# A change to a kernel

A Trainium2 kernel in raw Bass. Each change is traced through the code before it is run; then its result is given, and at the end why.

## The inputs

From the reference program:

~~~python
D_MODEL = 1024
BATCH = 1
SEQ = 256
DEPTH = 1
N_META = 16
BLOCK = 128
PAD_FRONT = BLOCK - N_META
N_HEADS = 8
QK_NOPE = 64
QK_ROPE = 32
V_DIM = 64
Q_LORA = 256
KV_LORA = 128
ROPE_THETA = 10000.0
ATTN_SCALE = (QK_NOPE + QK_ROPE) ** -0.5
ATTN_WIDTH = N_HEADS * V_DIM
CONV_DIM = 512
CONV_GROUPS = 8
CONV_W = 3
MIX_WIDTH = ATTN_WIDTH + CONV_DIM
IN_COLS = Q_LORA + KV_LORA + QK_ROPE + 3 * CONV_DIM
SPLITS = [Q_LORA, Q_LORA + KV_LORA, Q_LORA + KV_LORA + QK_ROPE,
          Q_LORA + KV_LORA + QK_ROPE + CONV_DIM, Q_LORA + KV_LORA + QK_ROPE + 2 * CONV_DIM]
N_GROUPS = 4
EXPERTS_PER_GROUP = 8
N_EXPERTS = N_GROUPS * EXPERTS_PER_GROUP
TOP_K = 2
D_FF = 256
EPS = 1e-6
NEG_INF = -1e30
POOL_WIDTH = 512
POOL_WINDOWS = (2, 4, 8, 16)
N_POOL_GROUPS = len(POOL_WINDOWS)
POOL_GROUP = POOL_WIDTH // N_POOL_GROUPS
N_Q_HEADS = 8
N_KV_HEADS = 2
HEAD_DIM = 64
Q_GROUP = N_Q_HEADS // N_KV_HEADS
Q_WIDTH = N_Q_HEADS * HEAD_DIM
KV_WIDTH = N_KV_HEADS * HEAD_DIM
def setup_inputs(seed=0):
    out = dict(first_inputs(seed))
    for name, value in second_inputs(seed + 1).items():
        if name != "x":
            out[name + "_2"] = value
    return out
def setup_inputs(seed=0):
    import zlib
    import numpy as np
    out = dict(_drawn_inputs(seed))
    spreads = {}
    factors = {'b_group_router': 4.423,
     'b_expert_router': 2.716,
     'norm_mix_2': 3.51,
     'pool_scale_2': 4.219,
     'sink_2': 64.0,
     'norm_ffn_2': 8.0}
    for name, (base, spread) in spreads.items():
        noise = np.random.default_rng([zlib.crc32(name.encode()), seed]).standard_normal(out[name].shape)
        drawn = base * np.exp(spread * noise) if base else spread * noise
        out[name] = __import__('jax').numpy.asarray(drawn.astype(out[name].dtype))
    for name, factor in factors.items():
        out[name] = (out[name] * factor).astype(out[name].dtype)
    return out
~~~

## The kernel

This version passes the check below. Parts that the changes do not touch are left out, as marked.

~~~python
from contextlib import ExitStack
import concourse.bass as bass
from concourse import mybir
F32 = mybir.dt.float32
F32R = mybir.dt.float32r
I32 = mybir.dt.int32
ALU = mybir.AluOpType
ACT = mybir.ActivationFunctionType
AX = mybir.AxisListType
P = 128
D = 1024
DT = D // P
TOK = 256
NT = TOK // P
# ... lines 15 to 26 left out
GROUPS, PER_GROUP, EXPERTS, FF = 4, 8, 32, 256
# ... lines 28 to 77 left out
V_GMIX = 0
V_GQ = V_GMIX + DT
# ... lines 80 to 82 left out
V_GCONV = V_GATT + CT
V_GFFN = V_GCONV + CT
V_GMIX2 = V_GFFN + DT
V_GFFN2 = V_GMIX2 + DT
V_PSC = V_GFFN2 + DT
# ... lines 88 to 98 left out
def two_blocks(nc, x, meta, consts, small, gains, positions, stream, out):
    ctx = ExitStack()
    with ctx:
# ... lines 102 to 107 left out
        h = sb("h", [P, NT, D])
        cst = sb("cst", [P, CN])
        vec = sb("vec", [P, VN])
        gain = sb("gain", [P, D])
# ... lines 112 to 120 left out
        xh = halved(single, NT, D)
        xl = halved(single[:, NT * D:2 * NT * D], NT, D)
        sel = halved(single[:, 2 * SLOT:], NT, PER_GROUP * CAP)
        selT = halved(single[:, 5 * SLOT // 2:], PAIRS, TOK)
        yh = single[:, 3 * SLOT:3 * SLOT + D]
        yl = single[:, 3 * SLOT + D:4 * SLOT]
# ... lines 127 to 152 left out
        xn = cut(NT + 1, D)
# ... lines 154 to 172 left out
        meta_raw = mrg.rearrange("p a b -> p (a b)")[0:META, 0:D]
# ... lines 174 to 177 left out
        gmix = work[:, cmix_at:cmix_at + NT * D].rearrange("p (a b) -> p a b", b=D)
        mix = work[:, cmix_at - NT * D:cmix_at].rearrange("p (a b) -> p a b", b=D)
# ... lines 180 to 182 left out
        mixb = xg.rearrange("p a b -> p (a b)").rearrange("p (a b) -> p a b", b=D)
        late = cst[:, C_DIST:C_QS]
        route = late.rearrange("p (a b) -> p a b", b=NT * EXPERTS)
# ... lines 186 to 198 left out
        xn2 = cut(NT, D)
        squares_at = top[0]
        at_hi, at_lo = cut(CT, TOK, dt=F32R), cut(CT, TOK, dt=F32R)
        squares = work[:, squares_at:squares_at + NT * D].rearrange("p (a b) -> p a b", b=D)
# ... lines 203 to 226 left out
        ssa, msa, rsa = scol(2), scol(2), scol(2)
        ssb, msb, rsb = scol(2), scol(2), scol(2)
        ssc, msc, rsc = scol(2), scol(2), scol(2)
        ssd, msd, rsd = scol(2), scol(2), scol(2)
        ssc2, msc2, ssd2, msd2 = scol(2), scol(2), scol(2), scol(2)
        sse, mse, rse = scol(2), scol(2), scol(2)
        ssf, msf, rsf = scol(2), scol(2), scol(2)
        ssf2, msf2 = ssc2, msc2
        sse2, mse2 = ssd2, msd2
        nsink = scol(HEADS)
        esink = scol(16)
        posf = scol(3)
        rs_sq, conv_scale = scol(3), scol(4)
        x_in, x1_in, out_st = sem("x_in"), sem("x1_in"), sem("out_st")
        const_in, const2_in, gain_in = sem("const_in"), sem("const2_in"), sem("gain_in")
        full = [sem(f"slot_full{i}") for i in range(SLOTS)]
        full2 = [sem(f"slot2_full{i}") for i in range(SLOTS)]
        used, split_used = sem("slots_used"), sem("split_used")
# ... lines 245 to 251 stand in the diff
            yp_ps yp_sb s2_ps nm2_done e2_done p2_done pt2_ps pt2_sb o2_ps o2_sb sig_done br_ps br_sb
            mg_done h3_ps h3_done f_ps fsg_done fh_sum fh_high fh_done facc_ps whi_done wlo_done o2_low yp_low mg_sum mg_high att_low cm_ps cm_sb sqs_done h4_done hg_done y_done""".split()
        s = {n: sem(n) for n in names}
        def is_aside(n):
            return ASIDE_AT <= n < ASIDE_END or AGAIN_AT <= n < AGAIN_END
        def aside_number(n):
            return n - ASIDE_AT - 1 if n < ASIDE_END else n - AGAIN_AT
        def ring_number(n):
            return n if n < ASIDE_AT else n - ASIDE if n < AGAIN_AT else n - ASIDE - AGAIN
        def ring_entry(r):
            return r if r < ASIDE_AT else r + ASIDE if r + ASIDE < AGAIN_AT else r + ASIDE + AGAIN
        def home(n):
            if not is_aside(n):
                return ring[:, ring_number(n) % SLOTS, :]
            i = aside_number(n)
            if i < 0:
                return yields[:]
            if i in (5, 6):
# ... lines 270 to 287 left out
        def split_columns(k, half):
            return slice(half * D, 4 * ZA if k < 2 and half else (half + 1) * D)
# ... lines 290 to 292 left out
        def split_high_half(act, k, half):
# ... lines 294 to 299 left out
            act.activation(w_hi[k % HIGHS][:, a], ring[:, place, a], ACT.Copy).then_inc(s["whi_done"], 1)
        def split_low_half(dve, k, half):
# ... lines 302 to 304 left out
            dve.tensor_tensor(ring_r[:, place, a], ring[:, place, a], w_hi[k % HIGHS][:, a].bitcast(F32), ALU.subtract
# ... lines 306 to 330 left out
        def attention_out(act, hp):
            act.wait_ge(s["o_ps"], 4 * (hp + 1))
            act.activation(mrg_hi[:, hp, :], ps[:, 6 + hp % 2, 0:TOK], ACT.Copy, scale=vec[:, V_GATT + hp:V_GATT + hp + 1])
            act.activation(sq[:, hp, :], ps[:, 6 + hp % 2, 0:TOK], ACT.Square).then_inc(s["sq_done"], 1)
        def attention_low(dve, hp):
            dve.wait_ge(s["sq_done"], CT + hp + 1)
            dve.scalar_tensor_tensor(mrg_lo[:, hp, :], ps[:, 6 + hp % 2, 0:TOK], vec[:, V_GATT + hp:V_GATT + hp + 1],
                                     mrg_hi[:, hp, :].bitcast(F32), ALU.mult, ALU.subtract).then_inc(s["att_low"], 1)
        def attention2_out(act, hp):
            act.wait_ge(s["o2_ps"], 4 * (hp + 1))
            act.activation(at_hi[:, hp, :], ps[:, 6 + hp % 2, 0:TOK], ACT.Copy).then_inc(s["o2_sb"], 1)
        def attention2_low(dve, hp):
            dve.wait_ge(s["o2_sb"], hp + 1)
            dve.tensor_tensor(at_lo[:, hp, :], ps[:, 6 + hp % 2, 0:TOK], at_hi[:, hp, :].bitcast(F32), ALU.subtract
# ... lines 345 to 365 left out
        def _(sp):
            sp.dma_start(cst[:, 0:C_FIRST], consts[:, 0:C_FIRST]).then_inc(const_in, 16)
            sp.dma_start(h[:, 0, :], x[0:P, :]).then_inc(x_in, 16)
            sp.dma_start(h[:, 1, :], x[P:TOK, :]).then_inc(x1_in, 16)
            sp.dma_start(vec[:, 0:V_RB], small[:, 0:V_RB]).then_inc(const_in, 16)
            for n in range(2):
                sp.dma_start(ring[:, n, 0:4 * ZA], stream[n][:, 0:4 * ZA]).then_inc(full[n], 16)
            sp.dma_start(vec[:, V_RB:], small[:, V_RB:]).then_inc(const2_in, 16)
# ... lines 374 to 376 left out
            for n in order:
                if is_aside(n):
                    if n >= AGAIN_AT:
                        sp.wait_ge(used, aside[1] + n - AGAIN_AT + 1)
                    if n == aside[1]:
                        sp.wait_ge(s["o_ps"], 2 * HEADS)
                        sp.wait_ge(s["convg_done"], CT)
                    if n == aside[6]:
                        sp.wait_ge(s["mix_ps"], 2 * NT)
                    if n == aside[8]:
                        sp.wait_ge(s["h1_done"], 2 * NT)
                    sp.dma_start(home(n), stream[entry_at(n)]).then_inc(x1_in if n == aside[0] else full2[aside_number(n)], 16)
                    continue
                gone = ring_entry(ring_number(n) - SLOTS)
                if 0 <= gone < Q_SLOT:
                    sp.wait_ge(split_used, gone + 1)
                elif Q_SLOT + 2 <= gone < SPLIT1 + 2:
                    sp.wait_ge(split_used, gone - 2 + 1)
                elif gone >= 0:
                    sp.wait_ge(used, gone + 1)
                sp.dma_start(home(n), stream[entry_at(n)]).then_inc(full[ring_number(n) % SLOTS], 16)
            sp.wait_ge(s["rounds_done"], 1)
            rounds = sp.value_load(rounds_i[0:1, 0:1], min_val=1, max_val=ROUNDS)
            with sp.Fori(LOOPED, rounds * GROUPS) as it:
                g = sp.snap(it % GROUPS)
                for k in range(MOE_GROUP):
                    n = B1 + LOOPED * MOE_GROUP + k
                    sp.wait_ge(used, it * MOE_GROUP + (B1 + k - SLOTS + 1))
                    sp.dma_start(home(n), stream[bass.ds(g * MOE_GROUP + B1 + k, 1)].rearrange("a p f -> p (a f)")
                                 ).then_inc(full[ring_number(n) % SLOTS], 16)
            sp.dma_start(gain[:], gains[:, 1, :]).then_inc(gain_in, 16)
            for n in range(B2 + FFN_SLOTS):
                if n < SLOTS:
                    sp.wait_ge(used, rounds * (GROUPS * MOE_GROUP) + (B1 + n - SLOTS + 1))
                else:
# ... lines 412 to 422 stand in the diff
            act.dma_start(meta_raw, meta).then_inc(x_in, 16)
            act.dma_start(pos_i[:], positions).then_inc(const_in, 16)
            act.wait_ge(s["init"], 1)
            act.activation(conv_scale[:, 0:1], conv_scale[:, 0:1], ACT.Copy)
            act.wait_ge(const_in, 48)
            for t in range(DT):
                act.wait_ge(s["turn_ps"], t + 1)
                act.activation(x_hi[:, t, :], ps[:, t, 0:COLS], ACT.Copy,
                               scale=vec[:, V_GMIX + t:V_GMIX + t + 1]).then_inc(s["turn_act"], 1)
                if t % 4 == 3:
                    split_high_half(act, 0, t // 4)
            split_high(act, 1)
            act.wait_ge(x_in, 32)
            act.activation(xn[0:META, 0, :], meta_raw, ACT.Square, accum_out=ssx[0:META, 0:1])
            act.activation(xn[:, 1, :], h[:, 0, :], ACT.Square, accum_out=ssx[:, 1:2])
            act.wait_ge(x1_in, 16)
            act.activation(xn[:, 2, :], h[:, 1, :], ACT.Square, accum_out=ssx[:, 2:3]).then_inc(s["ss_done"], 1)
            split_high(act, 2)
            split_high(act, 3)
            act.wait_ge(s["rs_done"], 1)
            for i, m, _ in TILES:
                act.wait_ge(s["z_ps"], i + 1)
                rs = rsx[0:m, i:i + 1]
                act.activation(xn[0:m, i, 0:KVL], ps[0:m, i, QL:QL + KVL], ACT.Square, scale=rs, accum_out=ssz[0:m, i:i + 1])
                if i:
                    act.activation(xn[0:m, i, KVL:KVL + QL], ps[0:m, i, 0:QL], ACT.Square, scale=rs,
                                   accum_out=ssz[0:m, 2 + i:3 + i])
                q0 = 0 if i else QL
                act.activation(zt[0:m, i, q0:ZA], ps[0:m, i, q0:ZA], ACT.Copy, scale=rs).then_inc(s["z_sb"], 1)
            act.wait_ge(s["z_ps"], 4)
            act.activation(rs_row, ps[:, 6, 0:COLS], ACT.Copy).then_inc(s["z_sb"], 1)
# ... lines 454 to 458 left out
            def conv_gate(m):
# ... lines 460 to 462 left out
                act.activation(gct[:, m % 2, 0:TOK + 2], ps[:, conv_bank(m, 0), 0:TOK + 2], ACT.Copy).then_inc(s["gc_sb"], 1)
# ... lines 464 to 470 left out
            for f in range(QL // P):
                act.activation(cqT[:, f, :], ps[:, 1, f * TOK:(f + 1) * TOK], ACT.Copy,
                               scale=vec[:, V_GQ + f:V_GQ + f + 1]).then_inc(s["c_sb"], 1)
            act.wait_ge(s["t3_ps"], 2)
            act.activation(ckvT, ps[:, 2, 0:COLS], ACT.Copy, scale=vec[:, V_GKV:V_GKV + 1]).then_inc(s["c_sb"], 1)
            act.wait_ge(s["t3_ps"], 3)
            act.activation(kT[NOPE:QKD, :, :], ps[NOPE:QKD, 0, 0:COLS].unsqueeze(1).to_broadcast([ROPE, HEADS, COLS]),
                           ACT.Copy).then_inc(s["kr_sb"], 1)
# ... lines 479 to 481 left out
            for i in range(NT):
                act.wait_ge(s["q_ps"], i + 1)
                act.activation(qtok[:, i, :], two_banks(4 + 2 * i)[:, 0:HEADS * QKD], ACT.Copy).then_inc(s["q_sb"], 1)
            act.wait_ge(s["pad_done"], 1)
            for i, m in enumerate((P, P, META)):
                act.wait_ge(s["v_ps"], i + 1)
                act.activation(v1[0:m, i, :].rearrange("p (a j b) -> p a j b", j=3, b=VD)[:, :, 0:3:2, :],
                               ps[0:m, 4 + i, :].rearrange("p (a j b) -> p a j b", j=2, b=VD), ACT.Copy
                               ).then_inc(s["v_sb"], 1)
            for hp in range(0, HEADS // 2, 2):
                act.wait_ge(s["qt_ps"], hp + 1)
                act.activation(qT[0:QKD, 2 * hp:2 * hp + 2, :], ps[0:QKD, qt_bank(hp), :].rearrange("p (a b) -> p a b", b=TOK),
                               ACT.Copy).then_inc(s["qt_act"], 1)
            split_high(act, 7)
            def beside(u):
# ... lines 497 to 507 left out
                if u == 7:
                    act.wait_ge(s["conv_ps"], 3 * CT)
                    conv_square(3)
                    for m in range(CT):
                        act.activation(mrg_hi[:, CT + m, :], mrg[:, m, :], ACT.Copy,
                                       scale=vec[:, V_GCONV + m:V_GCONV + m + 1]).then_inc(s["mrg_high"], 1)
# ... lines 514 to 520 left out
            for u in range(2 * HEADS + 1):
                if u < 2 * HEADS:
                    nk = META + P if u % 2 == 0 else COLS
                    act.wait_ge(s["nm_done"], u + 1)
                    act.activation(pm1[:, u % 3, 0:nk], pm1[:, u % 3, 0:nk], ACT.Exp, bias=nmx[:, u:u + 1], scale=-1.0,
                                   accum_out=psum_[:, u:u + 1]).then_inc(s["e_done"], 1)
                if u:
# ... lines 528 to 532 left out
                    act.activation(pt1[:, w % 2, 0:full_k], ps[:, 3 + w % 2, 0:full_k], ACT.Copy)
                    act.activation(pt1[0:META, w % 2, full_k:full_k + P], ps[0:META, 3 + w % 2, full_k:full_k + P],
                                   ACT.Copy).then_inc(s["pt_sb"], 1)
                    if FILL <= w < FILL + 4 * NT and (w - FILL) % 2:
                        j = (w - FILL) // 2
                        act.wait_ge(s["cm_ps"], j + 1)
                        act.activation(cmix[:, j, :], ps[:, share_bank(j), :], ACT.Copy).then_inc(s["cm_sb"], 1)
                beside(u)
            attention_out(act, CT - 1)
            for i in range(NT):
                act.wait_ge(s["mix_done"], 2 * i + 2)
                act.activation(two_banks(2 * i), mix[:, i, :], ACT.Square, accum_out=ssa[:, i:i + 1]).then_inc(s["ss_done"], 1)
            for t in range(DT):
                act.wait_ge(s["turn_ps"], 8 + 2 * (t // 4 + 1))
                act.activation(tT[:, t, 0:P], ps[:, 4 + t // 4, (t % 4) * P:(t % 4 + 1) * P], ACT.Copy,
                               scale=vec[:, V_GFFN + t:V_GFFN + t + 1]).then_inc(s["turn_act"], 1)
            act.wait_ge(s["turn_act"], 8 + DT)
            for i in range(NT):
                act.wait_ge(s["h1_done"], 2 * i + 2)
                act.activation(two_banks(4 - 2 * i), h[:, i, :], ACT.Square, accum_out=ssb[:, i:i + 1]).then_inc(s["ss_done"], 1)
            for i in range(NT):
                act.wait_ge(s["rs_done"], 3 + i + 1)
# ... lines 555 to 562 stand in the diff
                    act.activation(sg_s[:, i, :], ps[:, 3, i * FF:(i + 1) * FF], ACT.Silu, scale=rsb[:, i:i + 1]
                                   ).then_inc(s["ssg_done"], 1)
            def column_half(n):
                return slice(n * 512, (n + 1) * 512)
            def sum_squares(n):
                for i in range(NT):
                    act.wait_ge(s["moe_done"], 1 + n * (i + 1))
                    act.activation(xn2[:, i, column_half(n)], ps[:, 2 * i + n, :], ACT.Square, accum_out=(ssc, ssc2)[n][:, i:i + 1]
                                   ).then_inc(s["ss_done"], 1)
            def moe_group(it, first=False, ending=False):
                for t in (0, 1, 4, 5):
                    act.wait_ge(s["xg_ps"], it * (DT // 2) + (t // 2 + 1))
                    act.activation(xg[:, t, :], ps[:, gather_bank(t), (t % 2) * TOK:(t % 2 + 1) * TOK], ACT.Copy,
                                   scale=vec[:, V_GFFN + t:V_GFFN + t + 1]).then_inc(s["xg_act"], 1)
                if first:
                    act.wait_ge(s["rounds_done"], 1)
                    shared_silu()
                for p in range(PAIRS):
# ... lines 581 to 583 left out
                    act.activation(hid, ps[:, 5, 0:FF].rearrange("p (a b) -> p a b", b=P), ACT.Copy
                                   ).then_inc(s["hid_done"], 1)
                    for n in range(2):
                        act.wait_ge(s["y_ps"], it * (2 * PAIRS) + (2 * p + n + 1))
                        act.activation(yh[:, n * 512:(n + 1) * 512], ps[:, 6 + n, :], ACT.Copy,
                                       scale=wsl[:, p:p + 1]).then_inc(s["yh_done"], 1)
# ... lines 590 to 597 left out
            def row_squares(i):
                for n, sums in enumerate((ssd, ssd2)):
                    act.wait_ge(s["h2_done"], 2 * i + n + 1)
                    act.activation(xn2[:, i, column_half(n)], h[:, i, column_half(n)], ACT.Square, accum_out=sums[:, i:i + 1]
# ... lines 602 to 607 left out
            for t in range(DT):
                act.wait_ge(s["turn_ps"], 16 + t + 1)
                act.activation(u_hi[:, t, :], ps[:, t, 0:TOK], ACT.Copy,
                               scale=vec[:, V_GMIX2 + t:V_GMIX2 + t + 1]).then_inc(s["turn_act"], 1)
# ... lines 612 to 616 left out
            act.activation(row2, ps[:, 7, 0:TOK], ACT.Copy).then_inc(s["z2_sb"], 1)
# ... lines 618 to 622 left out
            for c in range(2):
                rows = slice((1 - c) * HD, (2 - c) * HD)
                last = act.activation(k2T[rows, c + 1, :], ps[rows, 1, 0:TOK], ACT.Copy)
            last.then_inc(s["k2_sb"], 1)
            def values_out():
                act.wait_ge(s["v2_ps"], 1)
                for i in range(NT):
                    for j in (0, 2):
                        last = act.activation(v2[:, i, :].rearrange("p (a j b) -> p a j b", j=3, b=HD)[:, :, j, :],
                                              ps[:, 6, i * P:(i + 1) * P].rearrange("p (a b) -> p a b", b=HD), ACT.Copy,
                                              scale=rsd[:, i:i + 1])
                last.then_inc(s["v2_sb"], 1)
            for u in range(2 * HEADS + 1):
                if u < 2 * HEADS:
                    hd = u // 2
                    act.wait_ge(s["nm2_done"], u + 1)
                    act.activation(pm2[:, u % 3, :], pm2[:, u % 3, :], ACT.Exp, bias=nmx[:, u:u + 1], scale=-1.0,
                                   accum_out=psum_[:, u:u + 1])
                    act.activation(esink[:, u:u + 1], vec[:, V_SINK + hd:V_SINK + hd + 1], ACT.Exp,
                                   bias=nmx[:, u:u + 1]).then_inc(s["e2_done"], 1)
                if u:
                    w = u - 1
                    act.wait_ge(s["pt2_ps"], w + 1)
                    act.activation(pt2[:, w % 2, :], ps[:, 4 + w % 2, 0:TOK], ACT.Copy).then_inc(s["pt2_sb"], 1)
# ... lines 647 to 654 left out
            for m in range(4):
                act.wait_ge(s["yp_ps"], m + 1)
                act.activation(yp_hi[:, m, :], ps[:, (4, 5, 0, 1)[m], 0:TOK], ACT.Copy,
                               scale=vec[:, V_PSC + m:V_PSC + m + 1]).then_inc(s["yp_sb"], 1)
# ... lines 659 to 661 left out
            for m in range(DT):
# ... lines 663 to 665 left out
                act.activation(mg_hi[:, m, :], gate[:, m, 0:TOK], ACT.Copy).then_inc(s["mg_high"], 1)
            for n in range(19, B2 + 2):
                split_high(act, SPLIT1 + n)
            def row_squares3(i):
                for n, sums in enumerate((sse, sse2)):
                    act.wait_ge(s["h3_done"], 2 * i + n + 1)
                    act.activation(squares[:, i, column_half(n)], h[:, i, column_half(n)], ACT.Square,
                                   accum_out=sums[:, i:i + 1]).then_inc(s["ss_done"], 1)
            row_squares3(0)
            for t in range(DT):
                act.wait_ge(s["turn_ps"], 24 + t + 1)
                act.activation(u_hi[:, t, :], ps[:, turned_bank(t), 0:TOK], ACT.Copy,
                               scale=vec[:, V_GFFN2 + t:V_GFFN2 + t + 1]).then_inc(s["turn_act"], 1)
# ... lines 679 to 684 left out
            for m in range(F2T):
                act.wait_ge(s["f_ps"], m + 1)
                act.activation(fpart[:, m % 2, :].rearrange("p (a b) -> p a b", b=TOK), ffn_banks(m)[:, :, TOK:2 * TOK], ACT.Copy
                               ).then_inc(s["fsg_done"], 1)
                if m == 0:
                    act.wait_ge(s["z2_ps"], 6)
                    act.activation(row2, ps[:, 3, 0:TOK], ACT.Copy).then_inc(s["z2_sb"], 1)
                share_high(m, 0)
                act.wait_ge(s["fh_sum"], 3 * m + 2)
                act.activation(fsg[:, m % 4, :], fsum[:, m % 2, 0:TOK], ACT.Silu).then_inc(s["fsg_done"], 1)
                share_high(m, 1)
                act.wait_ge(s["fh_sum"], 3 * m + 3)
                act.activation(fh_hi[:, m % 4, :], fh[:, m % 4, :], ACT.Copy).then_inc(s["fh_high"], 1)
                share_high(m, 2)
            def last_squares(i, n):
                act.wait_ge(s["h4_done"], 2 * i + n + 1)
                act.activation(ps[:, 2 * i + n, :], h[:, i, column_half(n)], ACT.Square, accum_out=(ssf, ssf2)[n][:, i:i + 1]
                               ).then_inc(s["ss_done"], 1)
            def result(i, n):
# ... lines 704 to 716 stand in the diff
            def rstd(ss, ms, rs, n, done):
                pool.tensor_scalar(ms, ss, 1.0 / n, EPS, ALU.mult, ALU.add).then_inc(s["pool_step"], 1)
                steps[0] += 1
                pool.wait_ge(s["pool_step"], steps[0])
                power(ms, rs).then_inc(done, 1)
            def power(ms, rs):
                return pool.tensor_tensor(rs, ms, cst[:, C_NHALF:C_NHALF + 1].to_broadcast([P, rs.shape[1]]), ALU.pow)
            for a, value in ((kT[QKD:P, :, :], 0.0), (ones_s, 1.0), (qT[QKD:P, :, :], 0.0)):
                pool.memset(a, value).then_inc(s["pool_step"], 1)
                steps[0] += 1
                pool.wait_ge(s["pool_step"], steps[0])
            pool.memset(v1, 0.0).then_inc(s["pad_done"], 1)
            pool.wait_ge(s["pad_done"], 1)
            pool.wait_ge(const_in, 48)
            pool.wait_ge(s["ss_done"], 1)
            rstd(ssx, msx, rsx, D, s["rs_done"])
            pool.wait_ge(s["z_sb"], 3)
            pool.tensor_scalar(msz[:, 0:3], ssz[:, 0:3], 1.0 / KVL, EPS, ALU.mult, ALU.add).then_inc(s["pool_step"], 1)
# ... lines 735 to 760 left out
            power(msm, rsm).then_inc(s["rsm_done"], 1)
            for k, (ss, ms, rs) in enumerate(((ssa, msa, rsa), (ssb, msb, rsb))):
                for i in range(NT):
                    pool.wait_ge(s["ss_done"], 1 + NT * k + i + 1)
                    rstd(ss[:, i:i + 1], ms[:, i:i + 1], rs[:, i:i + 1], D, s["rs_done"])
# ... lines 766 to 768 left out
            def half_mean(count, ss, ms):
                pool.wait_ge(s["ss_done"], count)
                pool.tensor_scalar(ms, ss, 1.0 / D, EPS, ALU.mult, ALU.add).then_inc(s["pool_step"], 1)
                steps[0] += 1
            def rstd_halves(count, ss, ms, ms2, rs):
                pool.wait_ge(s["ss_done"], count)
                pool.wait_ge(s["pool_step"], steps[0])
                pool.tensor_scalar(ms2, ss, 1.0 / D, ms, ALU.mult, ALU.add).then_inc(s["pool_step"], 1)
# ... lines 777 to 787 left out
            for c, w in enumerate(POOL_WINDOWS):
# ... lines 789 to 803 left out
                pool.tensor_tensor(dp[:, c, :], dp[:, c, :], zp[:, c, PAD:PAD + TOK], ALU.subtract).then_inc(s["dp_done"], 1)
# ... lines 805 to 808 left out
            for i in range(NT):
                a = slice(i, i + 1)
                half_mean(17 + 2 * i + 1, ssf[:, a], msf[:, a])
                rstd_halves(17 + 2 * i + 2, ssf2[:, a], msf[:, a], msf2[:, a], rsf[:, a])
        @block.vector
        def _(dve):
# ... lines 815 to 825 left out
            for t in range(DT):
                dve.wait_ge(s["turn_act"], t + 1)
                dve.scalar_tensor_tensor(x_lo[:, t, :], ps[:, t, 0:COLS], vec[:, V_GMIX + t:V_GMIX + t + 1],
                                         x_hi[:, t, :].bitcast(F32), ALU.mult, ALU.subtract).then_inc(s["turn_dve"], 1)
# ... lines 830 to 858 left out
            def rope(x1, x2, cos, sin, o1, o2, temps):
# ... lines 860 to 864 left out
                dve.tensor_tensor(o1, a, b, ALU.subtract)
# ... lines 866 to 922 left out
            def beside(u):
# ... lines 924 to 938 left out
                if u == 8:
                    for m in range(CT):
                        dve.wait_ge(s["mrg_high"], m + 1)
                        dve.scalar_tensor_tensor(mrg_lo[:, CT + m, :], mrg[:, m, :], vec[:, V_GCONV + m:V_GCONV + m + 1],
                                                 mrg_hi[:, CT + m, :].bitcast(F32), ALU.mult, ALU.subtract
# ... lines 944 to 967 left out
            dve.wait_ge(s["rsm_done"], 1)
# ... lines 969 to 971 left out
            def mixed(i):
                for n in range(2):
                    j = 2 * i + n
                    dve.wait_ge(s["mix_ps"], j + 1)
                    dve.wait_ge(s["cms_done"], j + 1)
                    dve.scalar_tensor_tensor(mix[:, i, n * 512:(n + 1) * 512], ps[:, j, :], rsm[:, 2 * i:2 * i + 1],
                                             cmix[:, j, :], ALU.mult, ALU.add).then_inc(s["mix_done"], 1)
            def with_gain(i):
                dve.wait_ge(s["mix_done"], 2 * i + 2)
                dve.tensor_tensor(gmix[:, i, :], mix[:, i, :], gain[:], ALU.mult).then_inc(s["gmix_done"], 1)
            def added(i):
                dve.wait_ge(s["rs_done"], 1 + i + 1)
                dve.wait_ge(s["gmix_done"], i + 1)
                for n in range(2):
                    a = slice(n * 512, (n + 1) * 512)
                    dve.scalar_tensor_tensor(h[:, i, a], gmix[:, i, a], rsa[:, i:i + 1], h[:, i, a], ALU.mult, ALU.add
                                             ).then_inc(s["h1_done"], 1)
# ... lines 989 to 1001 left out
            def rt_(k, w):
                a = route[:, k, 0:NT * w]
                return a if w == 1 else halves(a, w)
            def wide(a, w):
                return a.unsqueeze(2).to_broadcast([P, NT, w])
            def first_max(x, k, w):
                link(dve.tensor_reduce(rt_(k, 1), x, AX.X, ALU.max))
                for i in range(NT):
                    last = dve.scalar_tensor_tensor(rt_(k + 2, w)[:, i, :], x[:, i, :], rt_(k, 1)[:, i:i + 1],
                                                    cst[:, C_DESC:C_DESC + w], ALU.is_equal, ALU.mult)
                link(last)
                link(dve.tensor_reduce(rt_(k + 3, 1), rt_(k + 2, w), AX.X, ALU.max))
                link(dve.tensor_tensor(rt_(k + 4, w), rt_(k + 2, w), wide(rt_(k + 3, 1), w), ALU.is_equal))
                return rt_(k, 1), rt_(k + 4, w)
            W = GROUPS + EXPERTS
            for i in range(NT):
                dve.wait_ge(s["lg_ps"], i + 1)
                dve.wait_ge(s["rs_done"], 3 + i + 1)
                last = dve.scalar_tensor_tensor(logit[:, i, :], ps[:, i, 0:W], rsb[:, i:i + 1], vec[:, V_RB:V_RB + W],
                                                ALU.mult, ALU.add)
            link(last)
            gl, el = logit[:, :, 0:GROUPS], logit[:, :, GROUPS:W]
            gmax, group = first_max(gl, 2, GROUPS)
            dve.tensor_tensor(rt_(1, GROUPS), gl, wide(gmax, GROUPS), ALU.subtract).then_inc(s["route_a"], 1)
            link(dve.tensor_scalar(rt_(7, GROUPS), group, BIG, -BIG, ALU.mult, ALU.add))
            em = rt_(8, EXPERTS)
            link(dve.tensor_tensor(em.rearrange("p a (b c) -> p a b c", c=PER_GROUP),
                                   el.rearrange("p a (b c) -> p a b c", c=PER_GROUP),
                                   rt_(7, GROUPS).unsqueeze(3).to_broadcast([P, NT, GROUPS, PER_GROUP]), ALU.add))
# ... lines 1031 to 1037 stand in the diff
                dve.scalar_tensor_tensor(xl[:, i, :], h[:, i, :], rsb[:, i:i + 1], xh[:, i, :].bitcast(F32),
                                         ALU.mult, ALU.subtract).then_inc(s["xl_done"], 1)
            dve.wait_ge(s["chosen_done"], 1)
            link(dve.tensor_scalar(rankp[:, :, 0:EXPERTS], chosen, -1e4, 1e4, ALU.mult, ALU.add))
            low_rows(0)
            dve.wait_ge(s["rank_ps"], 1)
            link(dve.tensor_tensor(rankp[:, :, 0:EXPERTS], rankp[:, :, 0:EXPERTS], halves(ps[:, 2, 0:NT * EXPERTS], EXPERTS),
                                   ALU.add))
# ... lines 1046 to 1052 stand in the diff
                link(dve.tensor_tensor(rt_(11, 1), rt_(10, 1), rt_(12, 1), ALU.mult))
                link(dve.tensor_tensor(comb, h1, wide(rt_(10, 1), EXPERTS), ALU.mult))
                link(dve.tensor_tensor(rt_(9, EXPERTS), h2, wide(rt_(11, 1), EXPERTS), ALU.mult))
                link(dve.tensor_tensor(comb, comb, rt_(9, EXPERTS), ALU.add))
                link(dve.tensor_reduce(cnt[:, 0:1], ps[:, 2, NT * EXPERTS:(NT + 1) * EXPERTS], AX.X, ALU.max))
                link(dve.tensor_scalar(cnt[:, 1:2], cnt[:, 0:1], 1.0 / CAP, 0.5 - 0.5 / CAP, ALU.mult, ALU.add))
                link(dve.tensor_scalar(cnt[:, 2:3], cnt[:, 1:2], ROUND_MAGIC, None, ALU.add))
                link(dve.tensor_scalar(cnt[:, 3:4], cnt[:, 2:3], -ROUND_MAGIC, None, ALU.add))
                link(dve.tensor_scalar(cnt[:, 4:5], cnt[:, 3:4], 1.0, None, ALU.max))
                link(dve.tensor_scalar(cnt[:, 5:6], cnt[:, 4:5], float(GROUPS), -1.0, ALU.mult, ALU.add))
                dve.tensor_copy(rounds_i[:], cnt[:, 4:6]).then_inc(s["rounds_done"], 1)
            def select(ranks):
                for i in range(NT):
                    last = dve.tensor_tensor(
                        halves(sel[:, i, :], CAP), ranks[:, i, :].unsqueeze(2).to_broadcast([P, PER_GROUP, CAP]),
                        cst[:, C_IOTA:C_IOTA + CAP].unsqueeze(1).to_broadcast([P, PER_GROUP, CAP]), ALU.is_equal)
                last.then_inc(s["sel_done"], 1)
                return last
# ... lines 1071 to 1078 left out
            def shared_rows():
                dve.wait_ge(s["hst_ps"], 1)
                dve.tensor_copy(hs, halves(ps[:, 5, :], TOK)).then_inc(s["hst_sb"], 1)
            def column_half(n):
                return slice(n * 512, (n + 1) * 512)
            def with_moe_gain(i, n):
                dve.wait_ge(s["ss_done"], 6 + 2 * n + i)
                a = column_half(n)
                dve.tensor_tensor(mixb[:, i, a], ps[:, 2 * i + n, :], gain[:, a], ALU.mult).then_inc(s["gmoe_done"], 1)
            def moe_group(it, ranks=None, ahead=None, first=False, shared=False, ending=False):
# ... lines 1089 to 1102 left out
                for p in range(PAIRS):
# ... lines 1104 to 1116 left out
                    for n in range(2):
                        dve.wait_ge(s["yh_done"], it * (2 * PAIRS) + (2 * p + n + 1))
                        dve.scalar_tensor_tensor(yl[:, n * 512:(n + 1) * 512], ps[:, 6 + n, :], wsl[:, p:p + 1],
                                                 yh[:, n * 512:(n + 1) * 512].bitcast(F32), ALU.mult, ALU.subtract
# ... lines 1121 to 1139 left out
            for i in range(NT):
                dve.wait_ge(s["rs_done"], 5 + i + 1)
                dve.wait_ge(s["gmoe_done"], 3 + i)
                for n in range(2):
                    a = column_half(n)
                    dve.scalar_tensor_tensor(h[:, i, a], mixb[:, i, a], rsc[:, i:i + 1], h[:, i, a], ALU.mult, ALU.add
                                             ).then_inc(s["h2_done"], 1)
            for t in range(DT):
                dve.wait_ge(s["turn_act"], 16 + t + 1)
                dve.scalar_tensor_tensor(u_lo[:, t, :], ps[:, t, 0:TOK], vec[:, V_GMIX2 + t:V_GMIX2 + t + 1],
                                         u_hi[:, t, :].bitcast(F32), ALU.mult, ALU.subtract).then_inc(s["turn_dve"], 1)
# ... lines 1151 to 1202 left out
            for m in range(4):
                dve.wait_ge(s["yp_sb"], m + 1)
                dve.scalar_tensor_tensor(yp_lo[:, m, :], ps[:, (4, 5, 0, 1)[m], 0:TOK], vec[:, V_PSC + m:V_PSC + m + 1],
                                         yp_hi[:, m, :].bitcast(F32), ALU.mult, ALU.subtract).then_inc(s["yp_low"], 1)
            for m in range(DT):
# ... lines 1208 to 1216 left out
                dve.tensor_tensor(mg_lo[:, m, :], gate[:, m, 0:TOK], mg_hi[:, m, :].bitcast(F32), ALU.subtract
# ... lines 1218 to 1220 left out
            for i in range(NT):
                for n in range(2):
                    a = column_half(n)
                    dve.wait_ge(s["h3_ps"], 2 * i + n + 1)
                    dve.tensor_tensor(h[:, i, a], h[:, i, a], ps[:, 6 * i + n, :], ALU.add).then_inc(s["h3_done"], 1)
            for t in range(DT):
                dve.wait_ge(s["turn_act"], 24 + t + 1)
                dve.scalar_tensor_tensor(u_lo[:, t, :], ps[:, turned_bank(t), 0:TOK], vec[:, V_GFFN2 + t:V_GFFN2 + t + 1],
                                         u_hi[:, t, :].bitcast(F32), ALU.mult, ALU.subtract).then_inc(s["turn_dve"], 1)
# ... lines 1230 to 1238 left out
            for m in range(F2T):
# ... lines 1240 to 1245 left out
                dve.tensor_tensor(fsum[:, m % 2, 0:TOK], fsum[:, m % 2, 0:TOK], row2, ALU.mult).then_inc(s["fh_sum"], 1)
                share_low(m, 0)
                dve.wait_ge(s["fsg_done"], 2 * m + 2)
                dve.tensor_tensor(fh[:, m % 4, :], fsg[:, m % 4, :], fsum[:, m % 2, TOK:2 * TOK], ALU.mult
                                  ).then_inc(s["fh_sum"], 1)
                share_low(m, 1)
                dve.wait_ge(s["fh_high"], m + 1)
                dve.tensor_tensor(fh_lo[:, m % 4, :], fh[:, m % 4, :], fh_hi[:, m % 4, :].bitcast(F32), ALU.subtract
                                  ).then_inc(s["fh_done"], 1)
                share_low(m, 2)
            dve.wait_ge(gain_in, 48)
            for i in range(NT):
                for n in range(2):
                    a = column_half(n)
                    dve.wait_ge(s["facc_ps"], 2 * i + n + 1)
                    dve.scalar_tensor_tensor(h[:, i, a], ps[:, 2 * i + n, :], rse[:, i:i + 1], h[:, i, a], ALU.mult, ALU.add
                                             ).then_inc(s["h4_done"], 1)
                    dve.wait_ge(s["h4_done"], 2 * i + n + 1)
# ... lines 1264 to 1270 stand in the diff
                return pe.matmul(o, lhsT, rhs, start=start, stop=stop, **kw)
            def turn(o, a, rows=P):
                return pe.transpose(o, a, ident[0:rows, 0:rows])
            def split_ready(k, half):
                pe.wait_ge(s["wlo_done"], 2 * k + half + 1)
            def triple(o, stat_hl, mov_hl, first, last_k):
                (ah, al), (bh, bl) = stat_hl, mov_hl
                begin = mm(o, ah, bh, first, False, skip_group_check=True)
                mm(o, ah, bl, False, False, skip_group_check=True)
                return begin, mm(o, al, bh, False, last_k, skip_group_check=True)
            def chunk(o, k, half, acts, frees=0, turned_from=None, bank=0):
                split_ready(k, half)
                for t in range(DT):
                    if turned_from is not None:
                        pe.wait_ge(s["turn_dve"], turned_from + max(t, bank) + 1)
                    c = half * D + t * P
                    begin, last = triple(o, [w[:, c:c + P] for w in split_pair(k)], [a[:, t] for a in acts],
                                         t == 0, t == DT - 1)
# ... lines 1289 to 1321 left out
            for t in range(2, DT):
                split_ready(t // 4, (t % 4) * ZA // D if t % 4 < 2 else 1)
# ... lines 1324 to 1429 left out
            def conv_share(j, m):
# ... lines 1431 to 1435 left out
                c = (m % 2) * D + n * 512
# ... lines 1437 to 1463 left out
            def mix_share(m, pieces):
                split_ready(10 + m // 2, m % 2)
                pe.wait_ge(s["att_low"], m + 1)
                for j in pieces:
                    i, n = j // 2, j % 2
                    c = (m % 2) * D + n * 512
                    begin, last = triple(ps[:, j, :], [x[:, m, i * P:(i + 1) * P] for x in (mrg_hi, mrg_lo)],
                                         [w[:, c:c + 512] for w in split_pair(10 + m // 2)], m == 0, m == CT - 1)
                    if m == CT - 1:
                        last.then_inc(s["mix_ps"], 1)
# ... lines 1474 to 1487 left out
            for i in range(NT):
                idle_products(ps[:, 7, :], w_hi[2][:, 0:P], w_hi[2][:, 0:512], 0 if i else 6)
                for t in range(DT):
                    if t % 4 == 0:
                        pe.wait_ge(s["h1_done"], 2 * i + t // 4 + 1)
# ... lines 1493 to 1509 left out
                last.then_inc(s["lg_ps"], 1)
# ... lines 1511 to 1534 left out
            def shared_turned():
# ... lines 1536 to 1539 left out
                last.then_inc(s["hst_ps"], 1)
            def shared_down():
                slot_ready(pe, SH_DOWN_AT)
                pe.wait_ge(s["hst_sb"], 1)
                for i in range(NT):
                    for n in range(2):
                        for f in range(2):
                            last = mm(ps[:, 2 * i + n, :], hs[:, f, i * P:(i + 1) * P],
                                      home(SH_DOWN_AT)[:, f * D + n * 512:f * D + (n + 1) * 512], False, False,
# ... lines 1549 to 1551 left out
            def moe_group(it, g, moe_slot, freed, first=False, shared=False, ending=False):
# ... lines 1553 to 1558 left out
                if first:
                    pe.wait_ge(s["xh_done"], NT)
                def gather(chunks):
# ... lines 1562 to 1565 left out
                    if first and 0 in chunks:
                        pe.wait_ge(s["xl_done"], NT)
# ... lines 1568 to 1696 left out
            for t in range(DT):
                pe.wait_ge(s["turn_dve"], 10 + t + 1)
                for c, t in [(0, 0)] if t == 0 else [(0, 1), (1, 0), (1, 1)] if t == 1 else [(0, t), (1, t)]:
                    w = w_hi[SPLIT1 % HIGHS][:, c * D + t * P:c * D + (t + 1) * P]
                    mm(ps[:, c, 0:TOK], w, u_hi[:, t, :], t == 0, False, skip_group_check=True)
                    mm(ps[:, c, 0:TOK], w, u_lo[:, t, :], False, False, skip_group_check=True)
            for c in range(2):
                split_ready(SPLIT1, c)
                for t in range(DT):
                    last = mm(ps[:, c, 0:TOK], split_pair(SPLIT1)[1][:, c * D + t * P:c * D + (t + 1) * P], u_hi[:, t, :],
# ... lines 1707 to 1721 left out
            def values(i):
                for t in range(DT):
                    begin, last = triple(ps[:, 6, i * P:(i + 1) * P], [u[:, t, i * P:(i + 1) * P] for u in (u_hi, u_lo)],
                                         [w[:, D + t * P:D + (t + 1) * P] for w in split_pair(SPLIT1 + 4)], t == 0, t == DT - 1)
# ... lines 1726 to 1788 left out
            for m in range(DT):
# ... lines 1790 to 1793 left out
                for b, src in ((0, (yp_hi, yp_lo)), (1, (at_hi, at_lo))):
                    for k in range(4):
                        c = (m % 2) * D + (4 * b + k) * P
# ... lines 1797 to 1802 left out
            for k in range(DT):
# ... lines 1804 to 1806 left out
                for q in range(2 * NT):
                    i, nn = q // 2, q % 2
                    c = (k % 2) * D + nn * 512
# ... lines 1810 to 1823 left out
            def ffn_gate_up(m):
# ... lines 1825 to 1828 left out
                for b in range(2):
# ... lines 1830 to 1836 left out
                    for t in range(DT):
                        if m == b == 0:
                            pe.wait_ge(s["turn_dve"], 18 + max(t, 1) + 1)
                        c = b * D + t * P
# ... lines 1841 to 1847 left out
            def ffn_down(i2):
# ... lines 1849 to 1855 left out
                for k, (m, q) in enumerate(steps):
# ... lines 1857 to 1859 left out
                    c = (m % 2) * D + nn * 512
# ... lines 1861 to 1898 left out
def packed(inputs):
# ... lines 1900 to 1906 left out
    route = np.concatenate([np.asarray(inputs["w_group_router"])[0], np.asarray(inputs["w_expert_router"])[0]], 1)
    route = route.reshape(DT, P, -1).transpose(1, 0, 2).reshape(P, -1)
    maps = np.asarray(inputs["w_pool_group_2"])[0].transpose(1, 0, 2).reshape(P, -1)
    small = np.concatenate([
# ... lines 1911 to 1913 left out
        over(inputs["b_group_router"]), over(inputs["b_expert_router"]), over(inputs["sink_2"]), route, maps], 1)
# ... lines 1915 to 1917 left out
def weight_stream(inputs):
# ... lines 1919 to 1934 left out
    put(wi[0:D // 2, 0:ZA])
    put(wi[D // 2:D, 0:ZA])
# ... lines 1937 to 1979 left out
def kernel(**inputs):
# ... lines 1981 to 1996 left out
    out = nc.dram_tensor("out_dram", (TOK, D), F32, kind="ExternalOutput").ap()
    two_blocks(nc, *args, out)
    r = run_bass_kernel_spmd(nc, [{f"{n}_dram": a for n, a in arrays.items()}], core_ids=[0])
    return r.results[0]["out_dram"].reshape(1, TOK, D)
~~~

## The check

Each version is built for the chip and then run in the instruction-level simulator with its race detector on. The run must end, and the outputs must be finite and agree with the reference within bounds. A version can fail by a data race, a semaphore race, a deadlock, NaN or inf, wrong values, a read of memory that it has not written, or a refusal by the build. The simulator fills memory that was never written with NaN and refuses most reads of bytes that still belong to an earlier tile. The race detector takes semaphore waits and drains, with what follows from them, as order. Queue order serves between TensorE's matmuls and transposes, except in the row-tile case below; on another engine it does not order a compute instruction's write after an earlier compute instruction's read, whatever the distance. It also counts as data races, when nothing orders them, two engines on one PSUM bank and 32-partition quadrant, reads included; two matmuls from different row tiles of one tiling mode into one bank and quadrant; and two Pool instructions in which different Q7 cores both read or both write the same 16 partitions, the cores being counted from each operand's start partition. A wait on an engine's compute instruction covers its earlier compute instructions. Most reads of SBUF or PSUM bytes last written under another tensor's name are refused, padding included.

## Change 1, to the kernel above

~~~diff
--- before.py
+++ after.py
@@ -245,7 +245,7 @@
         names = """init ss_done rs_done xn_done turn_ps turn_act turn_dve z_ps z_sb rz_done zn_done kr_done
             conv_ps gc_sb conv_done convg_done mrg_high t3_ps c_sb kr_sb q_ps q_sb kn_ps kn_sb v_ps v_sb qr_done
             qt_ps qt_act qt_dve s_ps pad_done cu_done nm_done e_done p_done pt_ps pt_sb o_ps sq_done ssm_ps msm_done
-            rsm_done mix_ps mix_done h1_done xh_done xl_done hst_ps hst_sb lg_ps route_a route_b route_c route_d
+            rsm_done mix_ps mix_done h1_done xh_done xl_done hst_ps hst_sb lg_ps route_a route_b y_last y_left
             chosen_done rank_ps rounds_done sgu_ps ssg_done hs_done cms_done gmix_done gmoe_done dve_step pool_step sin_in tab_done
             sel_done rank_step st_ps st_sb xg_ps xg_act xg_dve gu_ps sg_done ht_done ht_ps hid_done y_ps yh_done yl_done
             moe_done h2_done z2_ps z2_sb q2_ps q2_sb k2_ps k2_sb v2_ps v2_sb g_ps g_sb zpad_done dp_done
@@ -412,11 +412,11 @@
                     sp.wait_ge(split_used, SPLIT1 + n - SLOTS + 1)
                 sp.dma_start(ring[:, place2(n), :], stream[B1 + GROUPS * MOE_GROUP + n]
                              ).then_inc(full2[n % SLOTS], 16)
-            for i in range(NT):
-                for n in range(2):
-                    sp.wait_ge(s["y_done"], n + 1 if i == 0 else 2 * NT)
-                    sp.dma_start(out[i * P:(i + 1) * P, n * 512:(n + 1) * 512], xn2[:, i, n * 512:(n + 1) * 512]
-                                 ).then_inc(out_st, 16)
+            for n in range(2):
+                sp.wait_ge(s["y_done"], n + 1)
+                sp.dma_start(out[0:P, n * 512:(n + 1) * 512], xn2[:, 0, n * 512:(n + 1) * 512]).then_inc(out_st, 16)
+            sp.wait_ge(s["y_left"], 1)
+            sp.dma_start(out[P:TOK, 512:D], xn2[:, 1, 512:D]).then_inc(out_st, 16)
             sp.wait_ge(out_st, 16 * 2 * NT)
         @block.scalar
         def _(act):
@@ -555,8 +555,8 @@
                 act.activation(xh[:, i, :], h[:, i, :], ACT.Copy, scale=rsb[:, i:i + 1]).then_inc(s["xh_done"], 1)
             act.wait_ge(s["route_a"], 1)
             act.activation(route[:, 1, 0:NT * GROUPS], route[:, 1, 0:NT * GROUPS], ACT.Exp).then_inc(s["route_b"], 1)
-            act.wait_ge(s["route_c"], 1)
-            act.activation(route[:, 12, 0:NT], route[:, 12, 0:NT], ACT.Exp).then_inc(s["route_d"], 1)
+            act.wait_ge(s["route_a"], 2)
+            act.activation(route[:, 12, 0:NT], route[:, 12, 0:NT], ACT.Exp).then_inc(s["route_b"], 1)
             def shared_silu():
                 act.wait_ge(s["sgu_ps"], NT)
                 for i in range(NT):
@@ -704,13 +704,15 @@
                 act.wait_ge(s["rs_done"], 11 + i + 1)
                 a = column_half(n)
                 act.wait_ge(s["hg_done"], 2 * i + n + 1)
-                act.activation(xn2[:, i, a], xn2[:, i, a], ACT.Copy, scale=rsf[:, i:i + 1]).then_inc(s["y_done"], 1)
+                act.activation(xn2[:, i, a], xn2[:, i, a], ACT.Copy, scale=rsf[:, i:i + 1]).then_inc(s["y_last" if i else "y_done"], 1)
             for i, n in ((0, 0), (0, 1), (1, 0)):
                 last_squares(i, n)
             result(0, 0)
+            last_squares(1, 1)
             result(0, 1)
-            last_squares(1, 1)
             result(1, 0)
+            act.wait_ge(s["y_last"], 1)
+            act.dma_start(out[P:TOK, 0:512], xn2[:, 1, column_half(0)]).then_inc(out_st, 16)
         @block.gpsimd
         def _(pool):
             steps = [0]
@@ -1031,7 +1033,7 @@
             m1, h1 = first_max(em, 13, EXPERTS)
             link(dve.scalar_tensor_tensor(rt_(9, EXPERTS), h1, -2 * BIG, em, ALU.mult, ALU.add))
             m2, h2 = first_max(rt_(9, EXPERTS), 18, EXPERTS)
-            dve.tensor_tensor(rt_(12, 1), m2, m1, ALU.subtract).then_inc(s["route_c"], 1)
+            dve.tensor_tensor(rt_(12, 1), m2, m1, ALU.subtract).then_inc(s["route_a"], 1)
             dve.tensor_tensor(chosen, h1, h2, ALU.add).then_inc(s["chosen_done"], 1)
             def low_rows(i):
                 dve.wait_ge(s["xh_done"], i + 1)
@@ -1046,7 +1048,7 @@
             def weights_and_rounds():
                 dve.wait_ge(s["route_b"], 1)
                 link(dve.tensor_reduce(rt_(0, 1), rt_(1, GROUPS), AX.X, ALU.add))
-                dve.wait_ge(s["route_d"], 1)
+                dve.wait_ge(s["route_b"], 2)
                 link(dve.tensor_scalar(rt_(10, 1), rt_(12, 1), 1.0, None, ALU.add))
                 link(dve.tensor_tensor(rt_(10, 1), rt_(10, 1), rt_(0, 1), ALU.mult))
                 link(dve.reciprocal(rt_(10, 1), rt_(10, 1)))
@@ -1264,7 +1266,7 @@
                     dve.tensor_tensor(xn2[:, i, a], h[:, i, a], gain[:, a], ALU.mult).then_inc(s["hg_done"], 1)
             dve.wait_ge(s["rs_done"], 11 + NT)
             dve.wait_ge(s["hg_done"], 2 * NT)
-            dve.tensor_scalar(xn2[:, 1, a], xn2[:, 1, a], rsf[:, 1:2], None, ALU.mult).then_inc(s["y_done"], 1)
+            dve.tensor_scalar(xn2[:, 1, a], xn2[:, 1, a], rsf[:, 1:2], None, ALU.mult).then_inc(s["y_left"], 1)
         @block.tensor
         def _(pe):
             def mm(o, lhsT, rhs, start, stop, **kw):
~~~

### Trace

1. The diff, hunk by hunk.
 - Names: `route_c route_d` become `y_last y_left`. The semaphore count is unchanged.
 - SP tail: four output DMAs become three. Row block 0 waits on `y_done`; block 1 columns 512:D wait on `y_left`. The final wait for `out_st` stays at `16 * 2 * NT`.
 - ACT routing: the second Exp waits `route_a` 2 and increments `route_b`.
 - ACT tail: `result` increments `y_last` for i = 1. `last_squares(1, 1)` moves ahead of `result(0, 1)`. ACT issues a DMA of block 1, columns 0:512, incrementing `out_st`.
 - DVE: the `m2 - m1` subtraction increments `route_a`; `weights_and_rounds` waits `route_b` 2; the last `tensor_scalar` increments `y_left`.

2. Names. Every printed use of `route_c` and `route_d` (one increment and one wait each) is replaced. `y_last` and `y_left` are keys of `s` through `s = {n: sem(n) for n in names}`, so `s["y_last" if i else "y_done"]` resolves for both i. Two names leave and two enter, so the semaphore budget does not move.

3. `route_a`. Can the wait for 1 be met by the wrong increment, or the wait for 2 too early? DVE increments first at `dve.tensor_tensor(rt_(1, GROUPS), gl, wide(gmax, GROUPS), ALU.subtract)`. The second increment comes after the `link` calls on `rt_(7)`, `em`, `first_max(em, 13, ...)`, `rt_(9)` and `first_max(..., 18, ...)`. The body of `link` is among the omitted lines. Independently of it, both increments come from engine instructions of one engine, and the Trainium skill's PSUM page states that the VectorE queue is strict FIFO and that an engine-attached update fires on completion. The check also lets a wait on an engine's compute instruction cover its earlier compute instructions. Value 1 means the group difference is written; value 2 means `rt_(12, 1)` is written as well. ACT reads `route[:, 1, 0:NT * GROUPS]` after 1 and `route[:, 12, 0:NT]` after 2. If the value is already 2 when ACT arrives at its first wait, the data it needs is there too. Closed.

4. `route_b`. ACT increments at the Exp on row 1 and then at the Exp on row 12, in one queue. DVE waits 1 before reducing `rt_(1, GROUPS)` and 2 before reading `rt_(12, 1)` into `rt_(10, 1)`. Value 2 requires both Exps, value 1 the first. Could this be a cycle? The second Exp needs `route_a` 2, which DVE issues before `chosen_done`, before `low_rows(0)` and before `weights_and_rounds` can be called, since that function is defined later. ACT has done its `xh_done` work before either Exp. No wait points backwards.
 Row 12 is not touched by the scratch rows either: the calls use 2 to 6, 13 to 17 and 18 to 22. Row 1 is in none of these sets.

5. ACT tail order and the statistics. `half_mean` waits `17 + 2 * i + 1` and `rstd_halves` waits `17 + 2 * i + 2`. By count:
 - (0,0) raises `ss_done` to 18
 - (0,1) raises it to 19
 - (1,0) raises it to 20
 - (1,1) raises it to 21

 The moved call is still the fourth, so each count names the same square sum. Pool computes `rsf[:, 0:1]` after 19 and `rsf[:, 1:2]` after 21, giving `rs_done` 12 and 13. `result(0, 0)` and `result(0, 1)` wait 12; `result(1, 0)` waits 13. 

6. Does the earlier `last_squares(1, 1)` create a cycle? It waits `h4_done` 4. DVE reaches that in its loop by waiting only `gain_in`, `facc_ps` and its own `h4_done`; none of these printed waits names `y_done`. The only thing now later than the wait is `result(0, 1)`, whose sole signal is `y_done`, awaited by SP for the output. By then SP has issued its stream loads. No cycle arises.

7. Does the moved call race on memory? It reads `h[:, 1, 512:1024]` and writes PSUM bank 3 and `ssf2[:, 1:2]`. The DVE instruction reading bank 3 is the one that sets `h4_done` 4, itself after `facc_ps` 4, so both the matmuls and the DVE read precede the write. The DVE multiply that follows reads `h` and `gain`, not PSUM; two reads of `h` do not conflict. Pool may now write `rsf[:, 1:2]` while `result(0, 1)` reads `rsf[:, 0:1]`; those are different words. `ssf2[:, 1:2]` is read by Pool after 21. Closed.

8. `y_done` under the new order. Previously DVE's increment could come only after `rs_done` 13, hence after `ss_done` 21, hence after `result(0, 1)` in ACT's queue. With the move, `rs_done` 13 no longer implies `result(0, 1)`. Could a DVE increment then satisfy SP's wait for 2? The DVE line now reads `.then_inc(s["y_left"], 1)`, and `result(1, 0)` goes to `y_last`. Only `result(0, 0)` and `result(0, 1)` raise `y_done`, to 1 and 2 in ACT order. SP's `n + 1` therefore matches halves 0 and 1 exactly.

9. SP's third DMA reads `xn2[:, 1, 512:D]`. Its writer is the DVE `tensor_scalar` with `a` left at `column_half(1)` by the loop. That instruction waits `rs_done` 13 and `hg_done` 4, so both its scale and its in-place input are complete. `y_left` has one increment and one wait for 1. In its tail ACT writes nothing in that half.

10. ACT's DMA. Issue order would not prove the activation finished before the DMA reads, but `act.wait_ge(s["y_last"], 1)` waits for the increment attached to `result(1, 0)`. That call's `i` is 1, so it does select `y_last`; one increment, one wait. The source `xn2[:, 1, column_half(0)]` is `[128, 512]`, the target `out[P:TOK, 0:512]` is 128 rows by 512. `column_half` is defined in ACT's function. Neither a cast nor a transpose is asked for if `xn2` has `cut`'s default dtype; the same tile was already stored to `out` by SP. The DMA page makes ACT one of the two HWDGE issuers, so the operand and queue are legal.

11. Coverage and `out_st`. Block 0 halves 0 and 1 and block 1 half 1 come from SP; block 1 half 0 comes from ACT. The four targets are disjoint and cover 256 x 1024. Each adds 16: 3 * 16 + 16 = 64 = `16 * 2 * NT`. Two queues feed one semaphore, and the DMA page warns that intermediate values of a shared semaphore do not identify which data has landed. Here the only printed wait is for 64, the full total, so no subset can meet it. SP therefore holds until ACT's store has landed too.

12. Weighing. The routing merge keeps one producer engine per semaphore with waits in the producers' order. The riskiest change is moving the square sum ahead of `result(0, 1)`, which would break a shared `y_done`; `.then_inc(s["y_left"], 1)` closes that. The riskiest new access is ACT's store, closed by `act.wait_ge(s["y_last"], 1)`. Nothing found leads to a failure; the remaining doubt is a use of the removed names in omitted lines. The forecast is that the version passes.

Verdict before the run: it passes the check (chance of passing: 95 in 100).

### Result

The version passed the check. It also gave the right result on a Trainium2 chip.

## Why change 1 passed

A near version failed with a semaphore race:

~~~text
SemaphoreRace: DVE (I-3095) increments semaphore 255:y_done from 3 to 4 and is not ordered after SP (I-574)'s wait for it >= 2, which can be met by Activation (I-1566) (incremented it to 2) and also by this update: on hardware the wait may pass after either.
~~~

From that version to this one (the hunks that bear on the fault; 3 others are left out):

~~~diff
--- before.py
+++ after.py
@@ -246,5 +246,5 @@
             conv_ps gc_sb conv_done convg_done mrg_high t3_ps c_sb kr_sb q_ps q_sb kn_ps kn_sb v_ps v_sb qr_done
             qt_ps qt_act qt_dve s_ps pad_done cu_done nm_done e_done p_done pt_ps pt_sb o_ps sq_done ssm_ps msm_done
-            rsm_done mix_ps mix_done h1_done xh_done xl_done hst_ps hst_sb lg_ps route_a route_b route_c route_d
+            rsm_done mix_ps mix_done h1_done xh_done xl_done hst_ps hst_sb lg_ps route_a route_b y_last y_left
             chosen_done rank_ps rounds_done sgu_ps ssg_done hs_done cms_done gmix_done gmoe_done dve_step pool_step sin_in tab_done
             sel_done rank_step st_ps st_sb xg_ps xg_act xg_dve gu_ps sg_done ht_done ht_ps hid_done y_ps yh_done yl_done
@@ -413,11 +413,9 @@
                 sp.dma_start(ring[:, place2(n), :], stream[B1 + GROUPS * MOE_GROUP + n]
                              ).then_inc(full2[n % SLOTS], 16)
-            for i in range(NT):
-                for n in range(2):
-                    if i == 1 and n == 0:
-                        continue
-                    sp.wait_ge(s["y_done"], n + 1 if i == 0 else 2 * NT)
-                    sp.dma_start(out[i * P:(i + 1) * P, n * 512:(n + 1) * 512], xn2[:, i, n * 512:(n + 1) * 512]
-                                 ).then_inc(out_st, 16)
+            for n in range(2):
+                sp.wait_ge(s["y_done"], n + 1)
+                sp.dma_start(out[0:P, n * 512:(n + 1) * 512], xn2[:, 0, n * 512:(n + 1) * 512]).then_inc(out_st, 16)
+            sp.wait_ge(s["y_left"], 1)
+            sp.dma_start(out[P:TOK, 512:D], xn2[:, 1, 512:D]).then_inc(out_st, 16)
             sp.wait_ge(out_st, 16 * 2 * NT)
         @block.scalar
@@ -707,5 +705,5 @@
                 a = column_half(n)
                 act.wait_ge(s["hg_done"], 2 * i + n + 1)
-                act.activation(xn2[:, i, a], xn2[:, i, a], ACT.Copy, scale=rsf[:, i:i + 1]).then_inc(s["y_done"], 1)
+                act.activation(xn2[:, i, a], xn2[:, i, a], ACT.Copy, scale=rsf[:, i:i + 1]).then_inc(s["y_last" if i else "y_done"], 1)
             for i, n in ((0, 0), (0, 1), (1, 0)):
                 last_squares(i, n)
@@ -714,5 +712,5 @@
             result(0, 1)
             result(1, 0)
-            act.wait_ge(s["y_done"], 2 * NT)
+            act.wait_ge(s["y_last"], 1)
             act.dma_start(out[P:TOK, 0:512], xn2[:, 1, column_half(0)]).then_inc(out_st, 16)
         @block.gpsimd
@@ -1269,5 +1267,5 @@
             dve.wait_ge(s["rs_done"], 11 + NT)
             dve.wait_ge(s["hg_done"], 2 * NT)
-            dve.tensor_scalar(xn2[:, 1, a], xn2[:, 1, a], rsf[:, 1:2], None, ALU.mult).then_inc(s["y_done"], 1)
+            dve.tensor_scalar(xn2[:, 1, a], xn2[:, 1, a], rsf[:, 1:2], None, ALU.mult).then_inc(s["y_left"], 1)
         @block.tensor
         def _(pe):
~~~

The place most likely to break is SP's `sp.wait_ge(s["y_done"], n + 1)` at value 2. The change moves `last_squares(1, 1)` ahead of `result(0, 1)`. That square sum raises `ss_done` to 21, Pool then raises `rs_done` to 13, and DVE's final `tensor_scalar` may run. So DVE can now finish before `result(0, 1)`.

The near version still ended that DVE line with `.then_inc(s["y_done"], 1)`. After `result(0, 0)`, the DVE increment could have supplied the 2, and SP would have stored block 0's second half before ACT scaled it. Its message says this: DVE's increment "is not ordered after" SP's wait for 2, which Activation's update or DVE's can meet. In that run DVE's came last, from 3 to 4; the race is in the missing order, not in the values seen.

Here `.then_inc(s["y_left"], 1)` and `s["y_last" if i else "y_done"]` leave `y_done` with two increments, both from ACT and in the order SP awaits. `y_left` and `y_last` have one increment and one wait each. The deciding rule, that an increment which a wait does not count on, and which follows neither that wait nor the increments it counts on, may not be able to meet the wait in place of one of them, shows in the message.

The kernel before the change shared `y_done` safely: `result(0, 1)` preceded `last_squares(1, 1)` in ACT's queue, so DVE's increment followed ACT's first two, the ones that SP's waits for 1 and 2 count on; ACT's third, from `result(1, 0)`, mattered only to the wait for all four.

The trace in hindsight. The forecast was right. Step 8 decided it: it saw that `rs_done` 13 "no longer implies `result(0, 1)`" and closed this with `y_left` and `y_last`, the fault that the near version's run shows. The counts in steps 5 and 11 recount correctly: `ss_done` 18 to 21, `rs_done` 12 and 13, and 3 * 16 + 16 = 64.

Step 4 is false in "the calls use 2 to 6, 13 to 17 and 18 to 22". `first_max` uses k, k + 2, k + 3 and k + 4, so rows 3, 14 and 19 are not used; row 12 stays untouched.

Steps 3 and 12 left `link` and possible uses of the removed names to omitted lines. The pass settles that no removed name is still looked up when the kernel is built.

To carry over. When a call is moved on one engine and its signal leads to another engine's increment of a shared semaphore, check that this increment still follows, for each earlier wait, either the increments that the wait counts on or the wait itself; otherwise give each producer its own semaphore.
